# A change to a kernel

A Trainium2 kernel in Tile for eight cores. Each change is traced through the code before it is run; then its result is given, and at the end why.

## The inputs

From the reference program:

~~~python
D_MODEL = 1024
BATCH = 1
SEQ = 512
DEPTH = 1
CHUNK = 64
H_A = 8
D_A = 64
H_I = 4
D_I = 64
TOPK_MAX = 256
SPARSE_Q_BLOCK = 32
H_B = 4
D_B = 64
DENSE_Q_BLOCK = 128
D_FF = ((8 * D_MODEL + 3 * 256 - 1) // (3 * 256)) * 256
RMS_EPS = 1e-6
MASK_VALUE = -1e30
W_QA = H_A * D_A
W_KA = H_A * D_A
W_VA = H_A * D_A
W_QB = H_B * 2 * D_B
W_KB = H_B * 2 * D_B
W_VB = H_B * 2 * D_B
W_QI = H_I * D_I
W_KI = D_I
W_WI = H_I
W_G = 2 * D_MODEL
_WIDTHS = [W_QA, W_KA, W_VA, W_QB, W_KB, W_VB, W_QI, W_KI, W_WI, W_G]
SPLITS = [int(v) for v in np.cumsum(_WIDTHS)[:-1]]
W_IN = int(sum(_WIDTHS))
kernel_name = 'hybrid_dsa_diffattn_gated_block'
_drawn_inputs = setup_float32
def setup_float32(seed: int = 0) -> dict:
    key = jax.random.key(0)
    ks = jax.random.split(key, 24)
    f32 = jnp.float32
    def w(k, shape, fan_in, gain=1.0):
        return jax.random.normal(k, shape, f32) * (gain * fan_in ** -0.5)
    def g(k, n):
        return 1.0 + 0.02 * jax.random.normal(k, (DEPTH, n), f32)
    return {
        'x': jax.random.normal(ks[0], (BATCH, SEQ, D_MODEL), f32),
        'c': jax.random.normal(ks[1], (BATCH, D_MODEL), f32),
        'w_ada': w(ks[2], (DEPTH, D_MODEL, 6 * D_MODEL), D_MODEL, 0.5),
        'b_ada': 0.02 * jax.random.normal(ks[3], (DEPTH, 6 * D_MODEL), f32),
        'norm1_g': g(ks[4], D_MODEL),
        'w_in': w(ks[5], (DEPTH, D_MODEL, W_IN), D_MODEL),
        'qn_a': g(ks[6], D_A),
        'kn_a': g(ks[7], D_A),
        'qn_b': g(ks[8], D_B),
        'kn_b': g(ks[9], D_B),
        'lam_q1': 0.1 * jax.random.normal(ks[10], (DEPTH, D_B), f32),
        'lam_k1': 0.1 * jax.random.normal(ks[11], (DEPTH, D_B), f32),
        'lam_q2': 0.1 * jax.random.normal(ks[12], (DEPTH, D_B), f32),
        'lam_k2': 0.1 * jax.random.normal(ks[13], (DEPTH, D_B), f32),
        'subln_g': g(ks[14], 2 * D_B),
        'w_up_a': w(ks[15], (DEPTH, H_A * D_A, D_MODEL), H_A * D_A),
        'w_up_b': w(ks[16], (DEPTH, H_B * 2 * D_B, D_MODEL), H_B * 2 * D_B),
        'w_o': w(ks[17], (DEPTH, D_MODEL, D_MODEL), D_MODEL),
        'norm2_g': g(ks[18], D_MODEL),
        'w_ff1': w(ks[19], (DEPTH, D_MODEL, D_FF), D_MODEL),
        'w_ff3': w(ks[20], (DEPTH, D_MODEL, D_FF), D_MODEL),
        'w_ff2': w(ks[21], (DEPTH, D_FF, D_MODEL), D_FF),
    }
def setup_float32(seed=0):
    import zlib
    import numpy as np
    out = dict(_drawn_inputs(seed))
    spreads = {}
    factors = {'norm1_g': 4.969,
     'qn_a': 8.0,
     'kn_a': 8.0,
     'qn_b': 8.0,
     'kn_b': 8.0,
     'lam_q1': 200.0,
     'lam_k1': 2.677,
     'lam_q2': 47.8,
     'lam_k2': 8.863,
     'subln_g': 24.622,
     'norm2_g': 8.0}
    for name, (base, spread) in spreads.items():
        noise = np.random.default_rng([zlib.crc32(name.encode()), seed]).standard_normal(out[name].shape)
        drawn = base * np.exp(spread * noise) if base else spread * noise
        out[name] = __import__('jax').numpy.asarray(drawn.astype(out[name].dtype))
    for name, factor in factors.items():
        out[name] = (out[name] * factor).astype(out[name].dtype)
    return out
def setup_inputs():
    return {k: jnp.asarray(v).astype(jnp.bfloat16) for k, v in setup_float32(0).items()}
~~~

## The kernel

This version passes the check below.

~~~python
from contextlib import ExitStack
import numpy as np
import concourse.bass as bass
from concourse import mybir
from concourse.masks import make_identity
DT = mybir.dt
BF = DT.bfloat16
F32 = DT.float32
FR = DT.float32r
ALU = mybir.AluOpType
AF = mybir.ActivationFunctionType
AX = mybir.AxisListType
GROUPS = [list(range(8))]
PERM = (0, 2, 1, 3, 4, 6, 5, 7)
EIGHT = ("core_a", "core_b", "hbm")
def input_shard_spec():
    return {
        "w_ff1": (None, None, EIGHT),
        "w_ff3": (None, None, EIGHT),
        "w_ff2": (None, EIGHT, None),
    }
def kernel(tc, ins, outs):
    nc = tc.nc
    pid = nc.partition_id()
    V, A, G, T, S_ = nc.vector, nc.scalar, nc.gpsimd, nc.tensor, nc.sync
    p_idx = np.arange(128)[:, None]
    x_idx = np.arange(512)[None, :]
    own = np.arange(512)[:, None]
    dist_np = (-np.abs(own - x_idx) + np.where(x_idx // 64 <= own // 64, 0.0, -1e30)).astype(np.float32)
    strip_d = -np.abs(p_idx + 384 - x_idx).astype(np.float32)
    strip_m = np.where(x_idx // 64 <= 6 + p_idx // 64, 0.0, -1e30).astype(np.float32)
    strip_np = (strip_d + strip_m).astype(np.float32)
    adm_np = np.where(np.arange(512)[None, :] < 64 * (np.arange(8)[:, None] + 1), 0.0, -1e38).astype(np.float32)
    slope_np = (2.0 ** (-2.0 * (np.arange(8) // 2 + 1)))[:, None].astype(np.float32)
    slopea_np = np.stack([2.0 ** -(2.0 * np.arange(4) + 1 + (p // 64)) for p in range(128)]).astype(np.float32)
    strip_t = nc.inline_tensor(strip_np, name="strip_tab")
    adm_t = nc.inline_tensor(adm_np, name="adm_tab")
    slope_t = nc.inline_tensor(slope_np, name="slope_tab")
    slopea_t = nc.inline_tensor(slopea_np, name="slopea_tab")
    dist_t = nc.inline_tensor(dist_np, name="dist_tab")
    w_in = ins["w_in"][0].rearrange("(k p) n -> p k n", p=128)
    w_ada = ins["w_ada"][0].rearrange("(k p) n -> p k n", p=128)
    x_in = ins["x"][0]
    b_ada = ins["b_ada"][0]
    def after(inst, earlier):
        tc.add_manual_dep(
            inst.ins, earlier.ins.name,
            mybir.DependencyInfo(mybir.DependencyClass.Sync, mybir.DependencyReason.DATA),
            reason="load behind the exchange",
        )
    with ExitStack() as es:
        sb = es.enter_context(tc.sbuf_pool(name="sb", bufs=1))
        ps = es.enter_context(tc.psum_pool(name="ps", bufs=4))
        es.enter_context(tc.manual_schedule())
        def st(shape, dt, name, tag=None):
            return sb.tile(shape, dt, name=name, tag=tag or name)
        def bank(name="a", dt=F32, cols=512):
            return ps.tile([128, cols], dt, name=name, tag=name, bufs={"a": 3, "s": 4, "w": 1}[name])
        def coll(outs_, sems=1):
            return tc.collective(replica_groups=GROUPS, shared_outs=outs_, sems=sems)
        def colload(eng, name, src, n):
            t = st([128, n], BF, name)
            eng.dma_start(out=t[:], in_=src.rearrange("(k p) -> p k", p=128))
            return t
        xo = st([64, 1024], BF, "xo", "scw")
        S_.dma_start(out=xo[:], in_=x_in[bass.ds(pid * 64, 64), :])
        ccol = colload(A, "ccol", ins["c"][0], 8)
        bcol1 = colload(A, "bcol1", b_ada[bass.ds(pid * 256, 256)], 2)
        wada1 = st([128, 8, 256], BF, "wada1", "C2")
        S_.dma_start(out=wada1[:], in_=w_ada[:, :, bass.ds(pid * 256, 256)])
        A.preload_act_table_set("natural_log_exp_and_others")
        widx = st([128, 8, 324], BF, "widx", "W1")
        S_.dma_start(out=widx[:], in_=w_in[:, :, 3072:3396])
        g1col = colload(A, "g1col", ins["norm1_g"][0], 8)
        slopea = st([128, 5], F32, "slopea")
        A.dma_start(out=slopea[:, 0:4], in_=slopea_t[:, :])
        A.dma_start(out=slopea[:, 4:5], in_=slope_t[bass.ds(pid, 1), :].to_broadcast([128, 1]))
        wsrc = st([128, 512], BF, "wsrc")
        G.memset(wsrc[:], 0.0)
        def warm_pe(n, tag="w"):
            pw = bank(tag)
            for _ in range(n):
                T.matmul(pw[:], lhsT=wsrc[:, 0:128], rhs=wsrc[:], start=True, stop=True)
        def opened(tag, cols=512):
            pz = bank(tag)
            T.matmul(pz[:, 0:cols], lhsT=wsrc[:, 0:128], rhs=wsrc[:, 0:cols], start=True, stop=False)
            return pz
        def modmm(wt, nb, tag="a"):
            pm = bank(tag)
            for j in range(nb):
                for k in range(8):
                    T.matmul(pm[:, 2 * j:2 * j + 2], lhsT=wt(k)[:, 128 * j:128 * j + 128], rhs=cs2[:, k, :], start=(k == 0), stop=(k == 7))
            return pm
        def modsum(pm, nb, mloc, bcol):
            V.tensor_reduce(out=mloc[:, 0:nb], in_=pm[:, 0:2 * nb].rearrange("p (j t) -> p j t", t=2), op=ALU.add, axis=AX.X)
            return V.tensor_add(mloc[:, 0:nb], mloc[:, 0:nb], bcol[:])
        def hilo(rs, n, p, name):
            hi = st([p, n], BF, name + "hi")
            V.tensor_copy(hi[:], rs)
            hif = st([p, n], F32, name + "hif")
            V.tensor_copy(hif[:], hi[:])
            lo = st([p, n], F32, name + "lo")
            V.tensor_sub(lo[:], rs, hif[:])
            return hif, lo
        warm_pe(8)
        idb = st([128, 128], BF, "idb")
        make_identity(nc, idb[:])
        epsc = st([128, 1], F32, "epsc")
        V.memset(epsc[:], 1e-6)
        eps16 = st([128, 1], F32, "eps16")
        V.memset(eps16[:], 1e-6 * 2.0 ** -68)
        sat = st([128, 1], F32, "sat")
        V.memset(sat[:], 40.0)
        ones_f = st([128, 128], F32, "ones_f")
        V.memset(ones_f[:], 1.0)
        bd = [st([128, 128], F32, f"bd{j}") for j in range(2)]
        for j in range(2):
            V.memset(bd[j][:], 0.0)
        blk_f = st([128, 128], F32, "blk_f")
        V.memset(blk_f[:], 0.0)
        V.memset(blk_f[0:64, 0:64], 1.0)
        V.memset(blk_f[64:128, 64:128], 1.0)
        ss2f = st([128, 2], F32, "ss2f")
        V.memset(ss2f[:], 0.0)
        zer = st([64, 128], F32, "zer")
        V.memset(zer[:], 0.0)
        ii = st([128, 64], BF, "ii")
        V.tensor_add(ii[:], idb[:, 0:64], idb[:, 64:128])
        iif = st([128, 64], F32, "iif")
        V.tensor_copy(iif[:], ii[:])
        bb = st([128, 128], F32, "bb")
        for j in range(2):
            V.tensor_copy(bb[:, 64 * j:64 * j + 64], ii[:])
        dup = [st([128, 128], BF, f"dup{h}") for h in range(2)]
        for h in range(2):
            V.memset(dup[h][:], 0.0)
            V.tensor_copy(dup[h][64 * h:64 * h + 64, :], bb[64 * h:64 * h + 64, :])
        idr = st([128, 128], FR, "idr")
        V.tensor_copy(idr[:], idb[:])
        ones_r = st([128, 128], FR, "ones_r")
        V.tensor_copy(ones_r[:], ones_f[:])
        blk_r = st([128, 128], FR, "blk_r")
        V.tensor_copy(blk_r[:], blk_f[:])
        qz = st([64, 4, 2, 2, 64], FR, "qz")
        for u in range(2):
            G.tensor_copy(qz[:, :, u, 1 - u, :], zer[:].rearrange("p (a b) -> p a b", a=2)[:, 0:1, :].to_broadcast([64, 4, 64]))
        cen = st([128, 8], F32, "cen")
        V.tensor_scalar(out=cen[:], in0=ccol[:], scalar1=-1.0, scalar2=80.0, op0=ALU.mult, op1=ALU.min)
        A.activation(out=cen[:], in_=cen[:], func=AF.Exp)
        V.tensor_scalar(out=cen[:], in0=cen[:], scalar1=1.0, scalar2=None, op0=ALU.add)
        csf = st([128, 8], F32, "csf")
        V.reciprocal(out=csf[:], in_=cen[:])
        V.tensor_mul(csf[:], csf[:], ccol[:])
        cs2 = st([128, 8, 2], BF, "cs2")
        V.tensor_copy(cs2[:, :, 0], csf[:])
        V.tensor_sub(cs2[:, :, 1], csf[:], cs2[:, :, 0])
        sq_a = st([64, 1024], BF, "sq_a", "D2")
        sso = st([64, 1], F32, "sso")
        A.activation(out=sq_a[:], in_=xo[:], func=AF.Square, accum_out=sso[:])
        lno = st([64, 1], F32, "lno")
        A.activation(out=lno[:], in_=sso[:], func=AF.Ln, scale=1.0 / 1024, bias=epsc[0:64, :])
        rso = st([64, 1], F32, "rso")
        A.activation(out=rso[:], in_=lno[:], func=AF.Exp, scale=-0.5)
        mall1 = st([128, 8, 2], F32, "mall1")
        rall1 = st([64, 8, 1], F32, "rall1")
        mloc1 = st([128, 2], F32, "mloc1")
        warm_pe(3)
        with coll([mall1[:], rall1[:]], sems=2) as cc:
            incr = cc.remote_dma_broadcast_einops(rall1[:], rso[:], remote_sem=cc.sems[1], repeat="R p f -> S p R f")
            ohl = hilo(rso[:], 1, 64, "o")
            dgo = st([64, 2, 64], BF, "dgo")
            for u in range(2):
                V.tensor_scalar(out=dgo[:, u, :], in0=idb[0:64, 0:64], scalar1=ohl[u][:, 0:1], scalar2=None, op0=ALU.mult)
            pm1 = modmm(lambda k: wada1[:, k, :], 2)
            pxo = bank()
            for k in range(8):
                for u in range(2):
                    T.matmul(pxo[:, 64 * k:64 * k + 64], lhsT=xo[:, 128 * k:128 * k + 128], rhs=dgo[:, u, :], start=(u == 0), stop=(u == 1))
            pxt = bank("s", BF, 1024)
            for k in range(8):
                T.transpose(pxt[:, 64 * k:64 * k + 64], xo[:, 128 * PERM[k]:128 * PERM[k] + 128], idb[0:64, 0:64])
            gate0 = modsum(pm1, 2, mloc1, bcol1)
            inc = cc.remote_dma_broadcast_einops(mall1[:], mloc1[:], remote_sem=cc.sems[0], repeat="R p f -> S p R f")
            warm_pe(16)
            widxr = st([128, 8, 388], FR, "widxr", "B4")
            A.copy(out=widxr[:, 4:8, 0:320], in_=widx[:, 4:8, 0:320])
            xownT = st([128, 8, 64], BF, "xownT")
            A.copy(out=xownT[:].rearrange("p a b -> p (a b)"), in_=pxt[:, 0:512])
            cc.wait_inc(cc.sems[0], inc, acquire=[mall1[:]])
            G.tensor_copy(widxr[:, 0:4, 0:320], widx[:, 0:4, 0:320])
            G.tensor_copy(widxr[:, :, 320:384], widx[:, :, 256:320])
            G.tensor_copy(widxr[:, :, 384:388], widx[:, :, 320:324])
            cc.wait_inc(cc.sems[1], incr, acquire=[rall1[:]])
        xt = st([128, 4, 1024], BF, "xt", "B1")
        for t in range(4):
            d = S_.dma_start(out=xt[:, t, :], in_=x_in[128 * t:128 * t + 128, :])
            if t == 0:
                after(d, gate0)
        wqk = st([128, 8, 4, 64], BF, "wqk", "W2")
        for j, base in enumerate((0, 1536, 512, 2048)):
            S_.dma_start(out=wqk[:, :, j, :], in_=w_in[:, :, bass.ds(pid * 64 + base, 64)])
        gq = st([128, 2], BF, "gq")
        for i, (lo_, nm) in enumerate(((0, "qn_a"), (64, "qn_b"), (0, "kn_a"), (64, "kn_b"))):
            S_.dma_start(out=gq[lo_:lo_ + 64, i // 2:i // 2 + 1], in_=ins[nm][0].unsqueeze(1))
        admt = st([128, 256], F32, "admt")
        for h in range(2):
            S_.dma_start(out=admt[64 * h:64 * h + 64, :], in_=adm_t[bass.ds(pid, 1), 256 * h:256 * h + 256].to_broadcast([64, 256]))
        m1 = mall1[:].rearrange("p r j -> p (r j)")
        a1 = st([128, 8], F32, "a1")
        V.scalar_tensor_tensor(out=a1[:], in0=m1[:, 8:16], scalar=1.0, in1=g1col[:], op0=ALU.add, op1=ALU.mult)
        hl = st([128, 8, 2, 64], FR, "hl", "gt")
        hof = st([128, 8, 64], F32, "hof", "E0")
        pI = bank()
        for q in range(2):
            sl_ = slice(4 * q, 4 * q + 4)
            V.tensor_mul(hof[:, sl_, :], pxo[:, 256 * q:256 * q + 256].rearrange("p (k r) -> p k r", k=4), a1[:, sl_].unsqueeze(2).to_broadcast([128, 4, 64]))
            V.tensor_add(hof[:, sl_, :], hof[:, sl_, :], m1[:, sl_].unsqueeze(2).to_broadcast([128, 4, 64]))
            A.copy(out=hl[:, sl_, 0, :], in_=hof[:, sl_, :])
        for q in range(2):
            sl_ = slice(4 * q, 4 * q + 4)
            V.tensor_sub(hl[:, sl_, 1, :], hof[:, sl_, :], hl[:, sl_, 0, :])
        for k in range(8):
            T.matmul(pI[:, 0:388], lhsT=hl[:, k, :, :].rearrange("p a b -> p (a b)"), rhs=widxr[:, k, :], start=(k == 0), stop=(k == 7))
        rall = st([128, 4], F32, "rall")
        V.tensor_copy(rall[0:64, :], rall1[:, 0:8:2, 0])
        V.tensor_copy(rall[64:128, :], rall1[:, 1:8:2, 0])
        xhl = hilo(rall[:], 4, 128, "x")
        dgx = st([128, 4, 2, 128], BF, "dgx")
        for t in range(4):
            A.activation(out=dgx[:, t, 0, :], in_=idb[:], func=AF.Copy, scale=xhl[0][:, t:t + 1])
            V.tensor_scalar(out=dgx[:, t, 1, :], in0=idb[:], scalar1=xhl[1][:, t:t + 1], scalar2=None, op0=ALU.mult)
        dgs = []
        for j in range(5):
            d_ = st([128, 128], FR, f"dgs{j}")
            A.activation(out=d_[:], in_=idb[:], func=AF.Copy, scale=slopea[:, j:j + 1])
            dgs.append(d_)
        hr = st([128, 8, 512], FR, "hr", "B5")
        hbs = [st([128, 4, 512], BF, f"hb{q}", f"X{q}") for q in range(2)]
        hb = [hbs[k // 4][:, k % 4, :] for k in range(8)]
        pxs = {}
        def xmm(k):
            px = bank("s")
            for t in range(4):
                for u in range(2):
                    T.matmul(px[:, 128 * t:128 * t + 128], lhsT=xt[:, t, 128 * k:128 * k + 128], rhs=dgx[:, t, u, :], start=(u == 0), stop=(u == 1))
            pxs[k] = px
        def xev(k, act):
            if act:
                A.activation(out=hr[:, k, :], in_=pxs[k][:], func=AF.Identity, scale=a1[:, k:k + 1], bias=m1[:, k:k + 1])
            else:
                V.tensor_scalar(out=hr[:, k, :], in0=pxs[k][:], scalar1=a1[:, k:k + 1], scalar2=m1[:, k:k + 1], op0=ALU.mult, op1=ALU.add)
        wqkr = st([128, 8, 256], FR, "wqkr", "B7")
        kall = st([128, 8, 64], F32, "kall", "D3")
        with coll([kall[:]]) as cc:
            rowI = st([128, 388], F32, "rowI", "E1")
            V.tensor_copy(rowI[:, 256:388], pI[:, 256:388])
            A.copy(out=rowI[:, 0:256], in_=pI[:, 0:256])
            pK = bank()
            T.matmul(pK[:, 0:64], lhsT=rowI[:, 256:384], rhs=iif[:], start=True, stop=True)
            kio = st([128, 64], F32, "kio")
            gate1 = V.tensor_copy(kio[:], pK[:, 0:64])
            pT = bank()
            pT2 = bank("w")
            for j in range(2):
                T.matmul((pT, pT2)[j][:, 0:64], lhsT=rowI[:, 128 * j:128 * j + 128], rhs=iif[:], start=True, stop=True)
            T.matmul(pT[:, 192:196], lhsT=bb[:], rhs=rowI[:, 384:388], start=True, stop=True)
            inc = cc.remote_dma_broadcast_einops(kall[:], kio[:], remote_sem=cc.sems[0], repeat="R p f -> S p R f")
            for j in range(2):
                for h in range(2):
                    blk = slice(64 * h, 64 * h + 64)
                    if j == 0:
                        V.tensor_copy(bd[j][blk, blk], pT[blk, 0:64])
                    else:
                        A.copy(out=bd[j][blk, blk], in_=pT2[blk, 0:64])
            wcol = st([128, 2], F32, "wcol")
            V.tensor_copy(wcol[0:64, :], pT[0:64, 192:196:2])
            V.tensor_copy(wcol[64:128, :], pT[64:128, 193:196:2])
            swt = [st([128, 64], F32, f"swt{j}") for j in range(2)]
            for j in range(2):
                V.tensor_scalar(out=swt[j][:], in0=iif[:], scalar1=wcol[:, j:j + 1], scalar2=None, op0=ALU.mult)
            for k in range(2):
                xmm(k)
                xev(k, k % 2 == 0)
            cc.wait_inc(cc.sems[0], inc, acquire=[kall[:]])
        G.tensor_copy(wqkr[:], wqk[:].rearrange("p k a b -> p k (a b)"))
        wv = st([128, 8, 192], BF, "wv")
        d = S_.dma_start(out=wv[:, :, 0:64], in_=w_in[:, :, bass.ds(pid * 64 + 1024, 64)])
        after(d, gate1)
        S_.dma_start(out=wv[:, :, 64:192], in_=w_in[:, :, bass.ds((pid // 2) * 128 + 2560, 128)])
        strips = st([128, 512], F32, "strips", "ptb")
        S_.dma_start(out=strips[:], in_=strip_t[:, :])
        wg = st([128, 8, 2, 128], BF, "wg")
        for xx in range(2):
            for h in range(2):
                S_.dma_start(out=wg[:, 4 * h:4 * h + 4, xx, :], in_=w_in[:, 4 * h:4 * h + 4, bass.ds(pid * 128 + (3396 + 1024 * xx), 128)])
        dist = st([128, 512], F32, "dist", "D1")
        for h in range(2):
            S_.dma_start(out=dist[64 * h:64 * h + 64, :], in_=dist_t[bass.ds(pid * 64, 64), :])
        wada2 = [st([128, 4, 512], BF, f"wada2{h}", f"Y{h}") for h in range(2)]
        for h in range(2):
            for k in range(4):
                S_.dma_start(out=wada2[h][:, k, :], in_=w_ada[:, 4 * h + k, bass.ds(pid * 512 + 2048, 512)])
        bcol2 = colload(S_, "bcol2", b_ada[bass.ds(pid * 512 + 2048, 512)], 4)
        g2col = colload(S_, "g2col", ins["norm2_g"][0], 8)
        lamv = st([128, 4, 64], BF, "lamv")
        for j, nm in enumerate(("lam_q1", "lam_k1", "lam_q2", "lam_k2")):
            S_.dma_start(out=lamv[:, j, :], in_=ins[nm][0:1, :].to_broadcast([128, 64]))
        sgcol = st([128, 1], BF, "sgcol")
        S_.dma_start(out=sgcol[:], in_=ins["subln_g"][0].unsqueeze(1))
        rel = [st([128, 512], F32, f"rel{j}", f"rel{j}") for j in range(2)]
        for j in range(2):
            pl = bank()
            T.matmul(pl[:], lhsT=bd[j][:], rhs=kall[:].rearrange("p a b -> p (a b)"), start=True, stop=True)
            if j == 0:
                A.activation(out=rel[j][:], in_=pl[:], func=AF.Relu)
            else:
                V.tensor_scalar(out=rel[j][:], in0=pl[:], scalar1=0.0, scalar2=None, op0=ALU.max)
        psc = bank()
        for j in range(2):
            for h in range(2):
                T.matmul(psc[64 * h:64 * h + 64, 0:256], lhsT=swt[j][:], rhs=rel[j][:, 256 * h:256 * h + 256], start=(j == 0), stop=(j == 1))
        sc0 = st([128, 256], F32, "sc0")
        scw = st([128, 256], F32, "scw", "scw")
        V.tensor_add(sc0[:], psc[:, 0:256], admt[:])
        for k in range(2, 8):
            xmm(k)
            xev(k, True)
        for k in range(8):
            G.tensor_copy(hb[k], hr[:, k, :])
        m8 = st([128, 16, 8], F32, "m8")
        rounds = iter(range(16))
        def topk(n):
            for _ in range(n):
                r = next(rounds)
                src = sc0 if r == 0 else scw
                V.max(out=m8[:, r, :], in_=src[:])
                if r < 15:
                    V.match_replace(out=scw[:], in_to_replace=m8[:, r, :], in_values=src[:], imm_value=-3.4e38)
        gqf = st([128, 2], F32, "gqf")
        V.tensor_scalar(out=gqf[:, 0:1], in0=gq[:, 0:1], scalar1=0.125, scalar2=None, op0=ALU.mult)
        V.tensor_copy(gqf[:, 1:2], gq[:, 1:2])
        strip = st([128, 512], FR, "strip")
        G.tensor_copy(strip[:], strips[:])
        topk(10)
        qkn = [st([128, 512], FR, f"qkn{j}") for j in range(2)]
        pqs = {}
        rsq = [st([128, 512], F32, f"rsq{j}") for j in range(2)]
        sqq = [st([128, 512], FR, f"sqq{j}") for j in range(2)]
        for j in (1, 0):
            pqs[j] = bank()
            for k in range(8):
                T.matmul(pqs[j][:], lhsT=wqkr[:, k, 128 * j:128 * j + 128], rhs=hr[:, k, :], start=(k == 0), stop=(k == 7))
            A.activation(out=sqq[j][:], in_=pqs[j][:], func=AF.Square)
        def qknorm(j):
            pms = bank("w")
            T.matmul(pms[:], lhsT=blk_r[:], rhs=sqq[j][:], start=True, stop=True)
            A.activation(out=rsq[j][:], in_=pms[:], func=AF.Ln, scale=1.0 / 64, bias=epsc[:])
            A.activation(out=rsq[j][:], in_=rsq[j][:], func=AF.Exp, scale=-0.5)
            return V.scalar_tensor_tensor(out=qkn[j][:], in0=pqs[j][:], scalar=gqf[:, j:j + 1], in1=rsq[j][:], op0=ALU.mult, op1=ALU.mult)
        sg = st([128, 8, 2, 64], BF, "sg")
        pgs = {}
        gths = {}
        def gatemm(xx):
            pgs[xx] = bank()
            for k in range(8):
                T.matmul(pgs[xx][:], lhsT=wg[:, k, xx, :], rhs=hb[k], start=(k == 0), stop=(k == 7))
        def gateact(xx):
            th = st([128, 512], F32, f"th{xx}", f"E{xx}")
            A.activation(out=th[:], in_=pgs[xx][:], func=AF.Exp, scale=-1.0)
            G.tensor_scalar(out=th[:], in0=th[:], scalar1=2.0 ** 57, scalar2=None, op0=ALU.min)
            gths[xx] = th
        def gateact2(xx):
            th = gths[xx]
            A.activation(out=th[:], in_=th[:], func=AF.Ln, bias=1.0)
            A.activation(out=sg[:, :, xx, :], in_=th[:].rearrange("p (a b) -> p a b", a=8), func=AF.Exp, scale=-1.0)
        vt = st([128, 4, 192], BF, "vt")
        def vproj(t):
            pv = bank()
            for k in range(8):
                T.matmul(pv[:, 0:192], lhsT=hb[k][:, 128 * t:128 * t + 128], rhs=wv[:, k, :], start=(k == 0), stop=(k == 7))
            A.copy(out=vt[:, t, :], in_=pv[:, 0:192])
        qknorm(1)
        vproj(0)
        gate2 = qknorm(0)
        for t in range(1, 4):
            vproj(t)
        wupb = [st([128, 2, 1024], BF, f"wupb{q}", f"Z{q}") for q in range(2)]
        wupa = st([128, 4, 1024], BF, "wupa", "B4")
        wo = st([128, 8, 1024], BF, "wo", "B5")
        for w, nm, nk in (((lambda k: wupb[k // 2][:, k % 2, :]), "w_up_b", 4), ((lambda k: wupa[:, k, :]), "w_up_a", 4), ((lambda k: wo[:, k, :]), "w_o", 8)):
            for k in range(nk):
                for h in range(2):
                    d = S_.dma_start(out=w(k)[:, 512 * h:512 * h + 512], in_=ins[nm][0, 128 * k:128 * k + 128, 512 * h:512 * h + 512])
                    if nm == "w_up_b" and k == 0 and h == 0:
                        after(d, gate2)
        wf1 = st([128, 8, 352], BF, "wf1", "W1")
        wf3 = st([128, 8, 352], BF, "wf3")
        for q in ((0, 4), (2, 6)):
            for k in q:
                for w, nm in ((wf1, "w_ff1"), (wf3, "w_ff3")):
                    S_.dma_start(out=w[:, k:k + 2, :], in_=ins[nm][0, 128 * k:128 * k + 256, :].rearrange("(k p) n -> p k n", p=128))
        wf2 = st([128, 3, 1024], BF, "wf2", "W2")
        for h in range(2):
            for b in range(3):
                m = 128 if b < 2 else 96
                S_.dma_start(out=wf2[0:m, b, 512 * h:512 * h + 512], in_=ins["w_ff2"][0, 128 * b:128 * b + m, 512 * h:512 * h + 512])
        qrc = st([64, 8, 64], FR, "qrc")
        kra = st([64, 8, 512], FR, "kra", "B1")
        vall = st([128, 4, 8, 64], BF, "vall")
        rcvb = st([128, 8, 64], BF, "rcvb")
        m2t = st([128, 8, 4], F32, "m2t")
        grc = st([128, 8, 128], BF, "grc")
        with coll([qrc[:], kra[:], vall[:], rcvb[:], m2t[:], grc[:]], sems=5) as cc:
            incq = cc.remote_dma_broadcast_einops(qrc[:], qkn[0][0:64, :].rearrange("p (s f) -> p s f", s=8), remote_sem=cc.sems[0], rearrange="R p S f -> S p R f")
            incq += cc.remote_dma_broadcast_einops(kra[:], qkn[1][0:64, :], remote_sem=cc.sems[0], repeat="R p f -> S p R f")
            negm = st([128, 4], F32, "negm")
            sums = st([128, 4], F32, "sums")
            rs = st([128, 4], F32, "rs")
            pes = []
            pSs = {}
            def bscore(i):
                n = 128 * (i + 1)
                pSs[i] = bank("s")
                T.matmul(pSs[i][:, 0:n], lhsT=qkn[0][64:128, 128 * i:128 * i + 128], rhs=qkn[1][64:128, 0:n], start=True, stop=False)
                T.matmul(pSs[i][:, 0:n], lhsT=dgs[4][:], rhs=strip[:, 384 - 128 * i:512], start=False, stop=True)
            def bmax(i):
                n = 128 * (i + 1)
                V.tensor_reduce(out=negm[:, i:i + 1], in_=pSs[i][:, 0:n], op=ALU.max, axis=AX.X, negate=True)
                pe = st([128, n], BF, f"p{i}")
                A.activation(out=pe[:], in_=pSs[i][:, 0:n], func=AF.Exp, bias=negm[:, i:i + 1], accum_out=sums[:, i:i + 1])
                pes.append(pe)
            for i in range(4):
                bscore(i)
            incv = cc.remote_dma_broadcast_einops(vall[:], vt[:, :, 0:64], remote_sem=cc.sems[4], repeat="R p t f -> S p t R f")
            gatemm(0)
            lpr = st([128, 2, 64], F32, "lpr")
            lsum = st([128, 2], F32, "lsum")
            G.tensor_mul(lpr[:], lamv[:, 0:4:2, :], lamv[:, 1:4:2, :])
            distr = st([128, 512], FR, "distr", "sqq0")
            G.tensor_copy(distr[:], dist[:])
            topk(1)
            for i in range(4):
                bmax(i)
            cc.wait_inc(cc.sems[0], incq, acquire=[qrc[:], kra[:]])
            for u in range(2):
                G.tensor_copy(qz[:, :, u, u, :], qrc[:, u:8:2, :])
            gateact(0)
            V.tensor_reduce(out=lsum[:], in_=lpr[:], op=ALU.add, axis=AX.X)
            topk(2)
            V.reciprocal(out=rs[:], in_=sums[:])
            topk(3)
            warm_pe(4)
            pts = [bank("s") for _ in range(4)]
            for i in range(4):
                dg = st([128, 128], BF, f"dg{i}")
                A.activation(out=dg[:], in_=idb[:], func=AF.Copy, scale=rs[:, i:i + 1])
                for jj in range(i + 1):
                    T.matmul(pts[jj][:, 128 * i:128 * i + 128], lhsT=pes[i][:, 128 * jj:128 * jj + 128], rhs=dg[:], start=True, stop=True)
            lex = st([128, 2], F32, "lex")
            A.activation(out=lex[:], in_=lsum[:], func=AF.Exp)
            ptb = st([128, 4, 512], BF, "ptb", "ptb")
            for jj in range(4):
                A.copy(out=ptb[:, jj, 128 * jj:512], in_=pts[jj][:, 128 * jj:512])
            gatemm(1)
            gateact(1)
            gateact2(0)
            po = bank()
            for jj in range(4):
                T.matmul(po[:, 128 * jj:512], lhsT=vt[:, jj, 64:192], rhs=ptb[:, jj, 128 * jj:512], start=(jj == 0), stop=(jj == 3))
            snd = st([128, 8, 64], BF, "snd")
            A.copy(out=snd[:].rearrange("p a b -> p (a b)"), in_=po[:])
            gateact2(1)
            incb = cc.remote_dma_broadcast_einops(rcvb[:], snd[:], remote_sem=cc.sems[1], rearrange="R p S f -> S p R f")
            cc.wait_inc(cc.sems[4], incv, acquire=[vall[:]])
            psA = [bank("s") for _ in range(4)]
            for j in range(4):
                for u in range(2):
                    T.matmul(psA[j][:], lhsT=qz[:, j, u, :, :].rearrange("p a b -> p (a b)"), rhs=kra[:, 2 * j + u, :], start=(u == 0), stop=False)
                T.matmul(psA[j][:], lhsT=dgs[j][:], rhs=distr[:], start=False, stop=False)
            mv = m8[:].rearrange("p a b -> p (a b)")
            sw = st([128, 128], F32, "sw")
            V.tensor_copy(sw[0:64, :], mv[64:128, :])
            V.tensor_copy(sw[64:128, :], mv[0:64, :])
            uns = st([128, 128], F32, "uns")
            V.tensor_tensor(out=uns[64:128, :], in0=mv[64:128, :], in1=sw[64:128, ::-1], op=ALU.is_le)
            V.tensor_tensor(out=uns[0:64, :], in0=mv[0:64, :], in1=sw[0:64, ::-1], op=ALU.is_lt)
            V.scalar_tensor_tensor(out=uns[:], in0=uns[:], scalar=2.5e38, in1=mv, op0=ALU.mult, op1=ALU.add)
            thr = st([128, 1], F32, "thr")
            V.tensor_reduce(out=thr[:], in_=uns[:], op=ALU.min, axis=AX.X)
            eq = st([128, 256], F32, "eq")
            V.tensor_scalar(out=eq[:], in0=sc0[:], scalar1=thr[:, 0:1], scalar2=None, op0=ALU.is_equal)
            nt = st([128, 1], F32, "nt")
            V.tensor_scalar(out=sw[:], in0=uns[:], scalar1=thr[:, 0:1], scalar2=0.0, op0=ALU.is_equal, op1=ALU.add, accum_out=nt[:])
            cum = st([128, 256], F32, "cum")
            V.tensor_tensor_scan(out=cum[:], data0=eq[:], data1=eq[:], initial=0.0, op0=ALU.add, op1=ALU.max)
            V.scalar_tensor_tensor(out=cum[:], in0=cum[:], scalar=nt[:, 0:1], in1=eq[:], op0=ALU.is_le, op1=ALU.mult)
            V.scalar_tensor_tensor(out=cum[:], in0=sc0[:], scalar=thr[:, 0:1], in1=cum[:], op0=ALU.is_gt, op1=ALU.add)
            msk = st([128, 256], BF, "msk")
            V.tensor_scalar(out=msk[:], in0=cum[:], scalar1=-1.0, scalar2=1e30, op0=ALU.add, op1=ALU.mult)
            negA = st([128, 4], F32, "negA")
            sumA = st([128, 4], F32, "sumA")
            rsA = st([128, 4], F32, "rsA")
            for j in range(4):
                for h in range(2):
                    T.matmul(psA[j][:, 256 * h:256 * h + 256], lhsT=dup[h][:], rhs=msk[:], start=False, stop=(h == 1))
            peA, ptA = [], []
            def amax(j):
                V.tensor_reduce(out=negA[:, j:j + 1], in_=psA[j][:], op=ALU.max, axis=AX.X, negate=True)
            def aexp(j):
                pe = st([128, 512], BF, f"pa{j}", f"p{j}")
                A.activation(out=pe[:], in_=psA[j][:], func=AF.Exp, bias=negA[:, j:j + 1], accum_out=sumA[:, j:j + 1])
                peA.append(pe)
            def atr(j):
                V.reciprocal(out=rsA[:, j:j + 1], in_=sumA[:, j:j + 1])
                dg = st([128, 128], BF, f"dga{j}", f"dg{j}")
                V.tensor_scalar(out=dg[:], in0=idb[:], scalar1=rsA[:, j:j + 1], scalar2=None, op0=ALU.mult)
                ptp = bank("s")
                for jj in range(4):
                    T.matmul(ptp[:, 128 * jj:128 * jj + 128], lhsT=peA[j][:, 128 * jj:128 * jj + 128], rhs=dg[:], start=True, stop=True)
                pta = st([128, 4, 128], BF, f"pta{j}")
                ptA.append((ptp, pta))
            def aev(j, act):
                ptp, pta = ptA[j]
                if act:
                    A.copy(out=pta[:].rearrange("p a b -> p (a b)"), in_=ptp[:])
                else:
                    V.tensor_copy(pta[:].rearrange("p a b -> p (a b)"), ptp[:])
                for jj in range(4):
                    T.matmul(poA[j // 2][:, 128 * (j % 2):128 * (j % 2) + 128], lhsT=vall[:, jj, 2 * j:2 * j + 2, :].rearrange("p a b -> p (a b)"), rhs=pta[:, jj, :], start=(jj == 0), stop=(jj == 3))
            pm2 = modmm(lambda k: wada2[k // 4][:, k % 4, :], 4, "w")
            for j in range(4):
                amax(j)
                aexp(j)
            incg = cc.remote_dma_broadcast_einops(grc[:], sg[:].rearrange("p c a b -> p c (a b)"), remote_sem=cc.sems[3], rearrange="R p S f -> S p R f")
            cc.wait_inc(cc.sems[1], incb, acquire=[rcvb[:]])
            ob = st([128, 4, 64], F32, "ob")
            obf = ob[:].rearrange("p a b -> p (a b)")
            nlam = st([128, 1], F32, "nlam")
            V.tensor_sub(nlam[:], lex[:, 1:2], lex[:, 0:1])
            V.tensor_scalar(out=nlam[:], in0=nlam[:], scalar1=-(0.8 - 0.6), scalar2=None, op0=ALU.add)
            V.scalar_tensor_tensor(out=ob[:], in0=rcvb[:, 1:8:2, :], scalar=nlam[:, 0:1], in1=rcvb[:, 0:8:2, :], op0=ALU.mult, op1=ALU.add)
            oab = st([128, 256], F32, "oab")
            V.tensor_scalar(out=oab[:], in0=obf, scalar1=2.0 ** 65, scalar2=-(2.0 ** 65), op0=ALU.min, op1=ALU.max)
            osq = st([128, 256], FR, "osq")
            A.activation(out=osq[:], in_=oab[:], func=AF.Square, scale=2.0 ** -34)
            for j in range(4):
                atr(j)
            sgf = st([128, 1], F32, "sgf")
            V.tensor_scalar(out=sgf[:], in0=sgcol[:], scalar1=0.8 * 2.0 ** -34, scalar2=None, op0=ALU.mult)
            pss = bank()
            T.matmul(pss[:, 0:256], lhsT=ones_r[:], rhs=osq[:], start=True, stop=True)
            poA = [bank(), bank()]
            aev(0, False)
            aev(1, True)
            rkp = st([128, 256], F32, "rkp")
            A.activation(out=rkp[:], in_=pss[:, 0:256], func=AF.Ln, scale=1.0 / 128, bias=eps16[:])
            A.activation(out=rkp[:], in_=rkp[:], func=AF.Exp, scale=-0.5)
            aev(2, False)
            aev(3, True)
            V.scalar_tensor_tensor(out=rkp[:], in0=pss[:, 0:256], scalar=2.0 ** 60, in1=rkp[:], op0=ALU.is_lt, op1=ALU.mult)
            yb = st([128, 4, 64], BF, "yb")
            V.scalar_tensor_tensor(out=yb[:].rearrange("p a b -> p (a b)"), in0=obf, scalar=sgf[:, 0:1], in1=rkp[:], op0=ALU.mult, op1=ALU.mult)
            mloc2 = st([128, 4], F32, "mloc2")
            modsum(pm2, 4, mloc2, bcol2)
            incm = cc.remote_dma_broadcast_einops(m2t[:], mloc2[:], remote_sem=cc.sems[2], repeat="R p f -> S p R f")
            cc.wait_inc(cc.sems[2], incm, acquire=[m2t[:]])
            cc.wait_inc(cc.sems[3], incg, acquire=[grc[:]])
        m2 = m2t[:].rearrange("p r j -> p (r j)")
        a2 = st([128, 8], F32, "a2")
        G.tensor_scalar(out=a2[:], in0=m2[:, 16:24], scalar1=1.0, scalar2=None, op0=ALU.add)
        G.tensor_mul(a2[:], a2[:], g2col[:])
        def up(w, y, pu):
            for k, c in [(k, c) for k in range(2) for c in range(8)] + [(k, c) for c in range(8) for k in (2, 3)]:
                if True:
                    T.matmul(pu[:, 64 * c:64 * c + 64], lhsT=w(k)[:, 128 * c:128 * c + 128], rhs=y[:, k, :], start=False, stop=(k == 3 and c == 7))
        pub = opened("a")
        pua = opened("s")
        pout = [opened("s", 256), opened("s", 256)]
        up(lambda k: wupb[k // 2][:, k % 2, :], yb, pub)
        mgb = st([128, 8, 64], F32, "mgb")
        yap = st([128, 4, 64], BF, "yap")
        for u in range(2):
            pov = poA[u][:, 0:256].rearrange("p (j w r) -> p j w r", j=2, w=2)
            for w in range(2):
                dst = yap[64 * w:64 * w + 64, 2 * u:2 * u + 2, :]
                if u == 0:
                    A.copy(out=dst, in_=pov[64 * w:64 * w + 64, :, w, :])
                else:
                    V.tensor_copy(dst, pov[64 * w:64 * w + 64, :, w, :])
        V.tensor_mul(mgb[:], pub[:].rearrange("p (a b) -> p a b", a=8), grc[:, :, 64:128])
        up(lambda k: wupa[:, k, :], yap, pua)
        mga = st([128, 8, 64], F32, "mga")
        mg = st([128, 8, 64], BF, "mg")
        for q in range(2):
            sl_ = slice(4 * q, 4 * q + 4)
            V.tensor_mul(mga[:, sl_, :], pua[:, 256 * q:256 * q + 256].rearrange("p (a b) -> p a b", a=4), grc[:, sl_, 0:64])
            V.tensor_add(mg[:, sl_, :], mga[:, sl_, :], mgb[:, sl_, :])
            for ps_ in range(8):
                for k in range(4 * q, 4 * q + 4):
                    T.matmul(pout[ps_ // 4][:, 64 * (ps_ % 4):64 * (ps_ % 4) + 64], lhsT=wo[:, k, 128 * PERM[ps_]:128 * PERM[ps_] + 128], rhs=mg[:, k, :], start=False, stop=(k == 7 and ps_ % 4 == 3))
        x2 = st([128, 8, 64], FR, "x2")
        sqx2 = st([128, 8, 64], FR, "sqx2", "D2")
        pss2 = bank()
        for q in range(2):
            for ps_ in range(4 * q, 4 * q + 4):
                V.scalar_tensor_tensor(out=x2[:, ps_, :], in0=pout[q][:, 64 * (ps_ % 4):64 * (ps_ % 4) + 64], scalar=m2[:, PERM[ps_]:PERM[ps_] + 1], in1=xownT[:, ps_, :], op0=ALU.mult, op1=ALU.add)
            A.activation(out=sqx2[:, 4 * q:4 * q + 4, :], in_=x2[:, 4 * q:4 * q + 4, :], func=AF.Square)
            for ps_ in range(4 * q, 4 * q + 4):
                T.matmul(pss2[:, 0:64], lhsT=ones_r[:], rhs=sqx2[:, ps_, :], start=(ps_ == 0), stop=(ps_ == 7))
        rs2 = st([128, 64], F32, "rs2")
        A.activation(out=rs2[:], in_=pss2[:, 0:64], func=AF.Ln, scale=1.0 / 1024, bias=epsc[:])
        A.activation(out=rs2[:], in_=rs2[:], func=AF.Exp, scale=-0.5)
        h2f = st([128, 8, 64], F32, "h2f")
        h2s = st([128, 8, 64], BF, "h2s")
        h2a = [st([128, 2, 8, 128], BF, f"h2a{q}", f"X{q}") for q in range(2)]
        with coll([h2a[0][:], h2a[1][:]], sems=4) as cc:
            incs = []
            for q in range(4):
                for ps_ in (2 * q, 2 * q + 1):
                    i = PERM[ps_]
                    V.scalar_tensor_tensor(out=h2f[:, ps_, :], in0=x2[:, ps_, :], scalar=a2[:, i:i + 1], in1=rs2[:], op0=ALU.mult, op1=ALU.mult)
                for ps_ in (2 * q, 2 * q + 1):
                    i = PERM[ps_]
                    if q % 2 == 0:
                        V.tensor_scalar(out=h2s[:, ps_, :], in0=h2f[:, ps_, :], scalar1=m2[:, 8 + i:9 + i], scalar2=None, op0=ALU.add)
                    else:
                        A.activation(out=h2s[:, ps_, :], in_=h2f[:, ps_, :], func=AF.Identity, bias=m2[:, 8 + i:9 + i])
                incs.append(cc.remote_dma_broadcast_einops(h2a[q // 2][:, q % 2], h2s[:, 2 * q:2 * q + 2, :].rearrange("p a r -> p (a r)"), remote_sem=cc.sems[q], repeat="R p f -> S p R f"))
            warm = st([128, 1], F32, "warm")
            A.activation(out=warm[:], in_=rs2[:, 0:1], func=AF.Silu)
            warm_pe(12)
            for q in range(4):
                cc.wait_inc(cc.sems[q], incs[q], acquire=[h2a[q // 2][:, q % 2]])
        gt = st([128, 3, 512], BF, "gt", "gt")
        pfs1 = [(bank("s"), bank("s")), (bank("s"), bank("s")), (bank(), bank())]
        for q in range(4):
            for b in range(3):
                m = 128 if b < 2 else 96
                for w, pf in zip((wf1, wf3), pfs1[b]):
                    for ps_ in (2 * q, 2 * q + 1):
                        T.matmul(pf[0:m, :], lhsT=w[:, PERM[ps_], 128 * b:128 * b + m], rhs=h2a[q // 2][:, q % 2, :, 64 * (ps_ % 2):64 * (ps_ % 2) + 64], start=(ps_ == 0), stop=(ps_ == 7))
        for b in range(3):
            m = 128 if b < 2 else 96
            sl = st([128, 512], F32, f"sl{b}", f"E{b % 2}")
            A.activation(out=sl[0:m, :], in_=pfs1[b][0][0:m, :], func=AF.Silu)
            V.tensor_mul(gt[0:m, b, :], sl[0:m, :], pfs1[b][1][0:m, :])
        fsnd = [st([128, 8, 256], BF, "fsnd0", "Y0"), st([128, 2, 8, 128], BF, "fsnd1", "Y1")]
        frcv = [st([128, 8, 256], BF, "frcv0", "X0"), st([128, 2, 8, 128], BF, "frcv1", "X1")]
        yall = [st([128, 8, 256], BF, f"yall{q}", f"Z{q}") for q in range(2)]
        yob = st([128, 4, 128], BF, "yob")
        out_v = outs[0][0].rearrange("(R r) (q h f) -> q h r R f", r=64, h=2, q=2)
        with coll([frcv[0][:], frcv[1][:], yall[0][:], yall[1][:]], sems=6) as cc:
            inca, incy = [], []
            pieces = [(fsnd[0][:], frcv[0][:], 0, 4), (fsnd[1][:, 0], frcv[1][:, 0], 4, 6), (fsnd[1][:, 1], frcv[1][:, 1], 6, 8)]
            def ff2(ps_, pf, bs):
                for b in bs:
                    m = 128 if b < 2 else 96
                    T.matmul(pf[:], lhsT=wf2[0:m, b, 128 * PERM[ps_]:128 * PERM[ps_] + 128], rhs=gt[0:m, b, :], start=(b == 0), stop=(b == 2))
            pf0 = [bank("s") for _ in range(4)]
            for bs in ((0,), (1,)):
                for ps_ in range(4):
                    ff2(ps_, pf0[ps_], bs)
            for i, (snd_, rcv_, lo, hi) in enumerate(pieces):
                for ps_ in range(lo, hi):
                    c = PERM[ps_]
                    if ps_ < 4:
                        pf = pf0[ps_]
                        ff2(ps_, pf, (2,))
                    else:
                        pf = bank()
                        ff2(ps_, pf, range(3))
                    dst = snd_[:, :, 64 * (ps_ - lo):64 * (ps_ - lo) + 64]
                    srcv = pf[:].rearrange("p (a b) -> p a b", a=8)
                    if ps_ % 2 == 0:
                        V.tensor_scalar(out=dst, in0=srcv, scalar1=m2[:, 24 + c:25 + c], scalar2=None, op0=ALU.mult)
                    else:
                        A.activation(out=dst, in_=srcv, func=AF.Copy, scale=m2[:, 24 + c:25 + c])
                inca.append(cc.remote_dma_broadcast_einops(rcv_, snd_, remote_sem=cc.sems[i], rearrange="R p S f -> S p R f"))
            psy = [opened("s", 256 if i == 0 else 128) for i in range(3)]
            for i, (snd_, rcv_, lo, hi) in enumerate(pieces):
                for j in range((hi - lo) // 2):
                    T.matmul(psy[i][:, 128 * j:128 * j + 128], lhsT=x2[:, lo + 2 * j:lo + 2 * j + 2, :].rearrange("p a b -> p (a b)"), rhs=idr[:], start=False, stop=False)
            for i, (snd_, rcv_, lo, hi) in enumerate(pieces):
                n = 64 * (hi - lo)
                warm_pe(4)
                cc.wait_inc(cc.sems[i], inca[i], acquire=[rcv_])
                for j in range((hi - lo) // 2):
                    for r in range(8):
                        T.matmul(psy[i][:, 128 * j:128 * j + 128], lhsT=rcv_[:, r, 128 * j:128 * j + 128], rhs=idb[:], start=False, stop=(r == 7 and 2 * j + 2 == hi - lo))
                dst = yob[:, lo // 2:hi // 2, :].rearrange("p a b -> p (a b)")
                if i != 1:
                    A.copy(out=dst, in_=psy[i][:, 0:n])
                else:
                    V.tensor_copy(dst, psy[i][:, 0:n])
                ydst = yall[0][:] if i == 0 else yall[1][:, :, 128 * (i - 1):128 * i]
                incy.append(cc.remote_dma_broadcast_einops(ydst, dst, remote_sem=cc.sems[3 + i], repeat="R p f -> S p R f"))
            for q in range(2):
                for i in ((0,), (1, 2))[q]:
                    ydst = yall[0][:] if i == 0 else yall[1][:, :, 128 * (i - 1):128 * i]
                    cc.wait_inc(cc.sems[3 + i], incy[i], acquire=[ydst])
                for h in range(2):
                    eng = S_ if h == 0 else A
                    eng.dma_start(out=out_v[q, h], in_=yall[q][64 * h:64 * h + 64, :, :])
~~~

## The check

Each version is built for the chip and then run in the instruction-level simulator with its race detector on. The run must end, and the outputs must be finite and agree with the reference within bounds. A version can fail by a data race, a semaphore race, a deadlock, NaN or inf, wrong values, a read of memory that it has not written, or a refusal by the build. The simulator fills memory that was never written with NaN and refuses most reads of bytes that still belong to an earlier tile. Tile gives a tile its slot at its first write; tiles of one tag take their slots in the order in which the code first writes them, while other ready work may be reordered; a deadlock over slots is found when the kernel is built.

## Change 1, to the kernel above

~~~diff
--- before.py
+++ after.py
@@ -449,7 +449,7 @@
             topk(2)
             V.reciprocal(out=rs[:], in_=sums[:])
             topk(3)
-            warm_pe(4)
+            gatemm(1)
             pts = [bank("s") for _ in range(4)]
             for i in range(4):
                 dg = st([128, 128], BF, f"dg{i}")
@@ -461,16 +461,20 @@
             ptb = st([128, 4, 512], BF, "ptb", "ptb")
             for jj in range(4):
                 A.copy(out=ptb[:, jj, 128 * jj:512], in_=pts[jj][:, 128 * jj:512])
-            gatemm(1)
-            gateact(1)
-            gateact2(0)
             po = bank()
             for jj in range(4):
                 T.matmul(po[:, 128 * jj:512], lhsT=vt[:, jj, 64:192], rhs=ptb[:, jj, 128 * jj:512], start=(jj == 0), stop=(jj == 3))
             snd = st([128, 8, 64], BF, "snd")
             A.copy(out=snd[:].rearrange("p a b -> p (a b)"), in_=po[:])
+            sgf = st([128, 1], F32, "sgf")
+            G.tensor_scalar(out=sgf[:], in0=sgcol[:], scalar1=0.8 * 2.0 ** -34, scalar2=None, op0=ALU.mult)
+            nlam = st([128, 1], F32, "nlam")
+            G.tensor_sub(nlam[:], lex[:, 1:2], lex[:, 0:1])
+            G.tensor_scalar(out=nlam[:], in0=nlam[:], scalar1=-(0.8 - 0.6), scalar2=None, op0=ALU.add)
+            incb = cc.remote_dma_broadcast_einops(rcvb[:], snd[:], remote_sem=cc.sems[1], rearrange="R p S f -> S p R f")
+            gateact(1)
+            gateact2(0)
             gateact2(1)
-            incb = cc.remote_dma_broadcast_einops(rcvb[:], snd[:], remote_sem=cc.sems[1], rearrange="R p S f -> S p R f")
             cc.wait_inc(cc.sems[4], incv, acquire=[vall[:]])
             psA = [bank("s") for _ in range(4)]
             for j in range(4):
@@ -527,26 +531,22 @@
                     V.tensor_copy(pta[:].rearrange("p a b -> p (a b)"), ptp[:])
                 for jj in range(4):
                     T.matmul(poA[j // 2][:, 128 * (j % 2):128 * (j % 2) + 128], lhsT=vall[:, jj, 2 * j:2 * j + 2, :].rearrange("p a b -> p (a b)"), rhs=pta[:, jj, :], start=(jj == 0), stop=(jj == 3))
+            warm_pe(8)
             pm2 = modmm(lambda k: wada2[k // 4][:, k % 4, :], 4, "w")
-            for j in range(4):
-                amax(j)
-                aexp(j)
-            incg = cc.remote_dma_broadcast_einops(grc[:], sg[:].rearrange("p c a b -> p c (a b)"), remote_sem=cc.sems[3], rearrange="R p S f -> S p R f")
             cc.wait_inc(cc.sems[1], incb, acquire=[rcvb[:]])
             ob = st([128, 4, 64], F32, "ob")
             obf = ob[:].rearrange("p a b -> p (a b)")
-            nlam = st([128, 1], F32, "nlam")
-            V.tensor_sub(nlam[:], lex[:, 1:2], lex[:, 0:1])
-            V.tensor_scalar(out=nlam[:], in0=nlam[:], scalar1=-(0.8 - 0.6), scalar2=None, op0=ALU.add)
             V.scalar_tensor_tensor(out=ob[:], in0=rcvb[:, 1:8:2, :], scalar=nlam[:, 0:1], in1=rcvb[:, 0:8:2, :], op0=ALU.mult, op1=ALU.add)
             oab = st([128, 256], F32, "oab")
             V.tensor_scalar(out=oab[:], in0=obf, scalar1=2.0 ** 65, scalar2=-(2.0 ** 65), op0=ALU.min, op1=ALU.max)
             osq = st([128, 256], FR, "osq")
             A.activation(out=osq[:], in_=oab[:], func=AF.Square, scale=2.0 ** -34)
             for j in range(4):
+                amax(j)
+                aexp(j)
+            incg = cc.remote_dma_broadcast_einops(grc[:], sg[:].rearrange("p c a b -> p c (a b)"), remote_sem=cc.sems[3], rearrange="R p S f -> S p R f")
+            for j in range(4):
                 atr(j)
-            sgf = st([128, 1], F32, "sgf")
-            V.tensor_scalar(out=sgf[:], in0=sgcol[:], scalar1=0.8 * 2.0 ** -34, scalar2=None, op0=ALU.mult)
             pss = bank()
             T.matmul(pss[:, 0:256], lhsT=ones_r[:], rhs=osq[:], start=True, stop=True)
             poA = [bank(), bank()]
~~~

### Trace

1. The diff, hunk by hunk.
 - `warm_pe(4)` becomes `gatemm(1)`: tag "w" loses one tile, and `pgs[1]` (tag "a") is now written before the four `pts` (tag "s").
 - The old `gatemm(1)`, `gateact(1)`, `gateact2(0)` leave the place before `po`. `sgf` and `nlam` are now built on `G` after `snd`. `incb` is issued before the gate activations.
 - `warm_pe(8)` (tag "w") is added before `pm2` (tag "w").
 - The `amax`/`aexp` loop and `incg` move behind `wait_inc(cc.sems[1], incb, ...)` and `osq`. The `V` versions of `nlam` and `sgf` are removed.

2. Tag "a", three slots. Is there a cycle for `pgs[1]` or `po`? The order of first writes is pqs[1], pqs[0], pv0, pv1, pv2, pv3, pgs[0], pgs[1], po, pss, poA[0], poA[1], pub. It equals the old order.
 - pgs[0], pgs[1] and po take slots that the earlier tiles, the pv tiles among them, have left. Each pv is released by `A.copy(out=vt[:, t, :]...)`, which precedes all of this on `A`.
 - pss follows pgs[0], released by the Exp in `gateact(0)`. poA[0] follows po, released by the `snd` copy. poA[1] follows pgs[1], released by the Exp in the moved `gateact(1)`.
 - `gateact(1)` needs only `gatemm(1)`, which needs `wg` and `hb`, both written long before. It needs nothing after poA. No cycle.

3. Tag "s", four slots: pSs 0–3, pts 0–3, psA 0–3, ptp 0–3. pts waits for the `bmax` Exps, and psA waits for the `ptb` copies.
 - ptp of `atr(0)` needs psA[0] released by `aexp(0)`. The new text runs `aexp` for j = 0 through 3, then `incg`, then `atr` for j = 0 through 3, so the release precedes the request. Had the loop landed after `atr`, it would have stuck; it did not.

4. Tag "w", one slot. `warm_pe(8)` writes a tile that nothing reads; its last access is a TensorE matmul. pm2 then takes the slot on the same queue, and the Trainium skill's PSUM page has matmuls start and complete in program order.
 - Do the zero matmuls leak into pm2? Each j starts with `start=(k == 0)`, so k = 0 overwrites. Columns 0:2 are complete before j = 1 clears the bits, and data is not cleared; j = 3 ends at column 8. The sums are unchanged. The preceding "w" tiles, `pms`, were read by Ln before this. The later `warm_pe(12)` waits for `modsum(pm2, ...)` on `V`, ahead in program order.

5. `A` order in hunk 2: lex Exp, four ptb copies, snd copy, Exp of pgs[1], Ln/Exp of th0, Ln/Exp of th1. Ln of th0 needs the `G` min of `gateact(0)`, issued before. Ln of th1 needs the `G` min of `gateact(1)`.
 - On `G`, sgf, the two nlam operations and possibly the trigger of incb stand before that min. sgf needs `sgcol` (an early load), nlam needs lex (earlier on `A`), and incb needs snd (earlier on `A`). None needs th1. This closes.

6. New Pool operands. `sgcol`, `lex`, `sgf`, `nlam` are SBUF tiles; no PSUM operand reaches `G`. sgf is bf16 in, fp32 out, one multiply by 0.8·2^-34; nlam is subtract, then add -(0.8-0.6). The formulas equal the removed ones.
 - Does the in-place second nlam operation cross Q7 cores? Both use the same 128 partitions with the same start, so each core reads what it wrote. Readers on `V` (`scalar=nlam[:, 0:1]`, `scalar=sgf[:, 0:1]`) come later in the text, and Tile places the cross-engine wait.
 - lex is written by `A.activation(out=lex[:], in_=lsum[:], func=AF.Exp)` above the new reads.

7. Exchange order. Broadcasts remain qrc, kra, vall, rcvb, grc, m2t, and waits remain sems[0], [4], [1], [2], [3], with one group on each semaphore apart from the qrc/kra pair, summed in `incq`. incb moves ahead of the sems[4] wait's neighbours, not across any wait.
 - Could a core block its peer? The rcvb wait now stands in front of `amax`. A peer's incb needs its own snd, which needs pes, vt and ptb, and it stands on `G` behind the `qz` copies (which wait for qrc), sgf and nlam; none depends on an amax result. grc is sent after aexp but waited for last. No ring of waits.

8. Moved `amax`/`aexp`. `V` runs msk, ob, oab, then amax 0–3; `A` runs osq after oab, then aexp 0–3. psA is complete after the `msk` matmuls with `stop=(h == 1)`, earlier on TensorE. negA, sumA, peA are written under the same names before `atr`. The `p{j}` tiles follow pes, last read in the pts matmuls. `oab`, `osq`, `ob` have own tags and disturb nothing.
 - sg is finished by `gateact2(1)` before incg reads it. th0 and th1 keep tags E0 and E1 in the same order.

9. PSUM collisions: the Exp of pgs[1] can run beside psA matmuls, but live tiles lie in different banks. Space: no tile is added, only moved.

10. Weighing: the riskiest new access is pgs[1] held longer in the three-slot tag, closed by `gateact(1)` standing before pss and poA. The next is psA held across the rcvb wait, closed by the aexp loop preceding atr. No step left a fault; the forecast is a pass.

Verdict before the run: it passes the check (chance of passing: 92 in 100).

### Result

The version passed the check.

## Why change 1 passed

A near version deadlocked:

~~~text
concourse.bass_interp.DeadlockException: Deadlock detected!
Tile w_903 (needed by I-904, InstMatmult from kernel.py::83) is waiting for a slot of tag 'w' (without tag= or offset=, a tile's tag is its name) of pool 'ps' (bufs=1); all of that tag's slots are held by w_863.
If the tiles on a line above must be live at the same time, raise bufs= for their tag or give some of them another tag.
Core 0, ins I-905, InstMatmult from kernel.py::83 deadlocked waiting for instruction I-904, InstMatmult from kernel.py::83 to start in instruction I-905
Core 0, ins I-906, InstMatmult from kernel.py::83 deadlocked waiting for instruction I-905, InstMatmult from kernel.py::83 to start in instruction I-906
[cut]
~~~

From that version to this one:

~~~diff
--- before.py
+++ after.py
@@ -467,7 +467,4 @@
             snd = st([128, 8, 64], BF, "snd")
             A.copy(out=snd[:].rearrange("p a b -> p (a b)"), in_=po[:])
-            gateact(1)
-            gateact2(0)
-            gateact2(1)
             sgf = st([128, 1], F32, "sgf")
             G.tensor_scalar(out=sgf[:], in0=sgcol[:], scalar1=0.8 * 2.0 ** -34, scalar2=None, op0=ALU.mult)
@@ -476,4 +473,7 @@
             G.tensor_scalar(out=nlam[:], in0=nlam[:], scalar1=-(0.8 - 0.6), scalar2=None, op0=ALU.add)
             incb = cc.remote_dma_broadcast_einops(rcvb[:], snd[:], remote_sem=cc.sems[1], rearrange="R p S f -> S p R f")
+            gateact(1)
+            gateact2(0)
+            gateact2(1)
             cc.wait_inc(cc.sems[4], incv, acquire=[vall[:]])
             psA = [bank("s") for _ in range(4)]
@@ -532,4 +532,5 @@
                 for jj in range(4):
                     T.matmul(poA[j // 2][:, 128 * (j % 2):128 * (j % 2) + 128], lhsT=vall[:, jj, 2 * j:2 * j + 2, :].rearrange("p a b -> p (a b)"), rhs=pta[:, jj, :], start=(jj == 0), stop=(jj == 3))
+            warm_pe(8)
             pm2 = modmm(lambda k: wada2[k // 4][:, k % 4, :], 4, "w")
             cc.wait_inc(cc.sems[1], incb, acquire=[rcvb[:]])
@@ -541,5 +542,4 @@
             osq = st([128, 256], FR, "osq")
             A.activation(out=osq[:], in_=oab[:], func=AF.Square, scale=2.0 ** -34)
-            warm_pe(8)
             for j in range(4):
                 amax(j)
~~~

The place most easily broken is tag "w", which `bank` gives one slot (`"w": 1`). `warm_pe(8)` and `pm2` take that slot one after the other. The passing text writes `warm_pe(8)` first. No instruction reads its tile, so its last access is its own last matmul, ahead of `modmm(...)` in the TensorE stream, and the slot frees without help from another engine.

The near version puts `warm_pe(8)` after `osq`, behind `modmm`. The message says a matmul's tile `w_903` waits for the slot that `w_863` holds; `kernel.py::83` is the matmul inside `warm_pe`, so `w_903` is the warm tile, and `w_863` is the "w" tile written just before it, `pm2`. The other lines that differ, the three gate activations, write no tile of tag "w". `pm2` is freed only by its reader, `modsum(pm2, 4, mloc2, bcol2)`. On the Vector stream that stands behind `aev(0, False)`, whose `V.tensor_copy(...)` reads `ptp`. The matmuls that write `ptp` in `atr` stand behind the waiting warm matmuls on TensorE. The circle closes: warm, `ptp`, `aev`, `modsum`, slot, warm.

The kernel enters `tc.manual_schedule()`, and the circle assumes each engine keeps the text order. The one-slot count is from the code and the message; the circle is read from the code, as the message is cut. The next "w" user in the passing text, `warm_pe(12)`, comes after `modsum`. A deadlock over slots is found when the kernel is built, so the near version gave no outputs to compare.

On a chip. No chip run of this version is shown, and a pass in the simulator leaves that open.

The trace in hindsight. The forecast was right. Step 4 decided it: the warm tile is unread, `pm2` follows it, and `warm_pe(12)` follows `modsum`. Step 10 ranked pgs[1] and psA riskier and left out the "w" slot, where the near version fell.
- Step 2, "`gateact(1)` needs only `gatemm(1)`": it also needs the E1 slot, held earlier by `rowI`.
- Step 3, "it would have stuck": `atr` reads `peA[j]`, a list that `aexp` fills, so with the loop behind it Python would find the list empty before any schedule (not run).
- Step 9, "no tile is added, only moved": `warm_pe(8)` adds a "w" tile and the removed `warm_pe(4)` takes one away; the net is zero.

The pass settles the doubts on the "a" and "s" slots when the kernel is built.

To carry over. When a filler matmul is added on a one-slot PSUM tag, check whether it comes before the tile it shares the slot with, or between that tile and its reader; in the second case follow the reader's engine stream back to TensorE.
